# A change to a kernel

A Trainium2 kernel in raw Bass. Each change is traced through the code before it is run; then its result is given, and at the end why.

## The inputs

From the reference program:

~~~python
D_MODEL = 1024
BATCH = 1
SEQ = 512
DEPTH = 1
DEC_BATCH = 8
DEC_SEQ = 1
PAST_LEN = 256
PAGE_SIZE = 128
MIX_WIDTH = D_MODEL
SB_WIDTH = MIX_WIDTH // 2
SSM_WIDTH = MIX_WIDTH - SB_WIDTH
SB_HEAD_DIM = 64
SB_HEADS = SB_WIDTH // SB_HEAD_DIM
SB_BIAS_LO = -7.0
SB_BIAS_HI = -4.0
SSM_GROUP = 16
SSM_GROUPS = SSM_WIDTH // SSM_GROUP
SSM_STATE = 64
IN_WIDTH = 3 * SB_WIDTH + SSM_WIDTH
MEM_TOKENS = 256
MEM_HEADS = 4
MEM_HEAD_DIM = D_MODEL // MEM_HEADS
D_FF = ((8 * D_MODEL // 3 + 127) // 128) * 128
CONV_W = 3
BLOCK_Q = 128
EPS = 1e-6
DT_MIN = 1e-3
DT_MAX = 1e-1
kernel_name = "hymba_s5_stickbreaking_memxattn_convffn_step"
~~~

The reference program's inputs, by name, type and shape:

~~~text
x_prompt: float32 [1, 512, 1024]
x_sample: float32 [8, 1, 1024]
cache_sb_k: float32 [1, 20, 128, 8, 64]
cache_sb_v: float32 [1, 20, 128, 8, 64]
page_table: int32 [8, 2]
state_ssm_re: float32 [1, 8, 32, 64]
state_ssm_im: float32 [1, 8, 32, 64]
state_conv: float32 [1, 8, 2, 2816]
cache_mem_k: float32 [1, 8, 256, 4, 256]
cache_mem_v: float32 [1, 8, 256, 4, 256]
mem_prompt: float32 [1, 256, 1024]
g_mix: float32 [1, 1024]
w_in: float32 [1, 1024, 2048]
sb_bias: float32 [1, 8]
lam_re: float32 [1, 32, 64]
lam_im: float32 [1, 32, 64]
log_dt: float32 [1, 32]
b_re: float32 [1, 32, 64, 16]
b_im: float32 [1, 32, 64, 16]
c_re: float32 [1, 32, 16, 64]
c_im: float32 [1, 32, 16, 64]
d_skip: float32 [1, 512]
w_glu: float32 [1, 512, 512]
b_glu: float32 [1, 512]
g_sb_out: float32 [1, 512]
g_ssm_out: float32 [1, 512]
w_out: float32 [1, 1024, 1024]
g_mem_q: float32 [1, 1024]
g_mem_kv: float32 [1, 1024]
w_mq: float32 [1, 1024, 1024]
w_mk: float32 [1, 1024, 1024]
w_mv: float32 [1, 1024, 1024]
w_mo: float32 [1, 1024, 1024]
g_ffn: float32 [1, 1024]
w_gate: float32 [1, 1024, 2816]
w_up: float32 [1, 1024, 2816]
conv_w: float32 [1, 3, 2816]
conv_b: float32 [1, 2816]
w_down: float32 [1, 2816, 1024]
g_final: float32 [1024]
~~~

## The kernel

This version passes the check below. Parts that the changes do not touch are left out, as marked.

~~~python
from contextlib import ExitStack, contextmanager
import numpy as np
import concourse.bass as bass
from concourse import mybir
F32 = mybir.dt.float32
F32R = mybir.dt.float32r
I32 = mybir.dt.int32
ALU = mybir.AluOpType
ACT = mybir.ActivationFunctionType
AX = mybir.AxisListType
P = 128
D = 1024
KT = D // P
TP = 512
NS = 8
T = TP + NS
HALF = T // 2
EPS = 1e-6
SBW = 512
AT = SBW // P
HEADS = 8
DH = 64
PAGES = 2
PAIRS = 16
GP = 32
CH = 4
NCH = TP // CH
MT = 256
MH = 4
LANE = 32
# ... lines 31 to 34 left out
N_U, N_Q, N_K, N_V, N_MK, N_MV, N_OUT, N_MQ, N_MO, N_GU, N_DOWN, N_END = (
    0, 4, 8, 12, 16, 26, 34, 42, 50, 58, 102, 126)
MK_AT, GLU_AT = (16, 17, 19, 21, 22, 23, 24, 25), (18, 20)
MK_SLOT, GLU_SLOT = (16, 17, 20, 23, 24, 25, 26, 27), (18, 19, 21, 22)
# ... lines 39 to 43 left out
COL = {}
# ... lines 45 to 58 left out
        self.eng, self.sem, self.count = eng, sem, 0
# ... lines 60 to 70 left out
def build(nc, xT, memT, wblk, cols_d, bc_d, dskip_d, consts_d, pages_d, kpool, vpool, kmem, vmem,
# ... lines 72 to 75 left out
    def sem(name):
        return ctx.enter_context(nc.semaphore(name))
    def sbuf(where, name, shape, dt=F32):
        return where.enter_context(nc.sbuf_tensor(name, shape, dt))
    with ctx:
# ... lines 81 to 106 left out
        kT = sbuf(sbctx, "kT", [P, AT, T])
# ... lines 108 to 141 left out
        yT = cube(near, 5632, AT, T)
# ... lines 143 to 146 left out
        m_hi = sbuf(midctx, "m_hi", [P, KT, MT], F32R)
        m_lo = sbuf(midctx, "m_lo", [P, KT, MT], F32R)
        kpg = sbuf(midctx, "kpg", [P, 4, SBW])
        vpg = sbuf(midctx, "vpg", [P, 4, SBW])
        qdz = sbuf(midctx, "qdz", [P, AT, NS * LANE])
        az = sbuf(midctx, "az", [P, PAGES, NS, LANE])
        dz = sbuf(midctx, "dz", [P, 4, PAGES * NS * HEADS])
        dq = sbuf(midctx, "dq", [P, PAGES * P])
        midctx.close()
        qm = cube(near, 0, KT, T)
        prob = near[:, 4160:6208].rearrange("p (h q t) -> p h q t", h=2, q=4)
        probT = cube(near, 6208, 2, TP)
        drow = near[:, 7232:7488]
        stat = near[:, 7488:7512].rearrange("p (h s q) -> p h s q", h=2, s=3)
# ... lines 161 to 166 stand in the diff
        pz = vtok[:, :, :].rearrange("p a (c w) -> p (a c) w", w=LANE).rearrange(
            "p (t c) w -> p t c w", t=2)
        sbctx.close()
# ... lines 170 to 179 left out
        pj = ctx.enter_context(nc.psum_tensor("pj", [P, 4, 512], F32))
        aux = ctx.enter_context(nc.psum_tensor("aux", [P, 4, 512], F32))
# ... lines 182 to 191 left out
        kv_stored = sem("kv_stored")
# ... lines 193 to 196 left out
        block_done = sem("block_done")
        evacuated = sem("evacuated")
# ... lines 199 to 211 left out
        y_read = sem("y_read")
        dskip_loaded = sem("dskip_loaded")
        acc_added = sem("acc_added")
        stats_done = sem("stats_done")
# ... lines 216 to 245 left out
        y_done = sem("y_done")
# ... lines 247 to 249 left out
        qk_done = sem("qk_done")
# ... lines 251 to 260 left out
        o_read = sem("o_read")
# ... lines 262 to 274 left out
        da_ready = sem("da_ready")
        dav_pg = sem("dav_pg")
        dav_read = sem("dav_read")
# ... lines 278 to 283 stand in the diff
        smax_done = sem("smax_done")
        p_exp = sem("p_exp")
        p_ready = sem("p_ready")
# ... lines 287 to 311 left out
        def col(name, i=0, n=1):
            return cols[:, COL[name] + i:COL[name] + i + n]
# ... lines 314 to 317 left out
        def slot(e):
            return pj[:, 2 * (e % 2):2 * (e % 2) + 2, 0:HALF]
        def w_pair(n):
            if n == N_END - 2:
                return last_hi[:, :], last_lo[:, :]
            at_ = 0 if n == N_END - 1 else n % 2
# ... lines 324 to 326 left out
        def wait_low(eng, n, half=2):
# ... lines 328 to 356 left out
        def cache_part(c, at_):
            if c % 6 == 5:
                return cache_tail[at_ // D][:, at_ % D:at_ % D + MT]
            return caches[:, c % 6, at_:at_ + MT]
        def cache_count(c):
            return (32 if c % 6 == 5 else 16) * (c // 6 + 1)
        def page_of(m):
            c, t, s = m // 8, m // 4 % 2, m % 4
            return PAGES * (4 * c + s) + t
# ... lines 366 to 372 stand in the diff
        def wt_bank(g):
            return g if g < 4 else 2 + g % 2
        block = ctx.enter_context(nc.Block())
        @block.sync
        def _(sp_eng):
            eng = sp_eng
            def load_block(n):
                if n >= 4:
                    wait_low(eng, n - 4)
                eng.dma_start(w_raw[:, n % 4, :], wblk[WBLK.get(n, n)]).then_inc(raw_loaded[n % 4], 16)
            def load_blocks(first, last):
                with eng.Fori(0, (last - first) // 4) as i:
                    for s in range(4):
                        eng.wait_ge(lo_done, low_count(first + s - 4, 2) + i * 8)
                        eng.dma_start(w_raw[:, (first + s) % 4, :], wblk[i * 4 + (first + s)]).then_inc(
# ... lines 388 to 407 left out
            eng.wait_ge(evacuated, 16)
            eng.dma_start(k_out, kT[:, :, :]).then_inc(kv_stored, 16)
            eng.dma_start(v_out, vtok[:, :, :]).then_inc(kv_stored, 16)
            eng.wait_ge(vtail_read, 1)
            eng.dma_start(vs_out, vs).then_inc(kv_stored, 16)
# ... lines 413 to 417 left out
            eng.wait_ge(y_done, 5)
# ... lines 419 to 423 left out
            def load_values(m):
                n = page_of(m)
                load_page(n, value_slot(m), vpool, vpg_loaded[m % 8])
            for n in range(8):
                load_keys(n)
            for n in range(8, NS * PAGES):
                eng.wait_ge(dscore_pg, n - 7)
                load_keys(n)
# ... lines 432 to 447 stand in the diff
            eng.wait_ge(evacuated, N_OUT + 2)
            eng.dma_start(mk_out, mkT).then_inc(stored, 16)
            eng.dma_start(mv_out, mv).then_inc(stored, 16)
            eng.wait_ge(block_done, N_OUT)
# ... lines 452 to 459 left out
            eng.wait_ge(kv_stored, 16 * 3)
# ... lines 461 to 474 left out
            eng.wait_ge(kv_stored, 16 * 3)
            eng.wait_ge(stored, 16 * 21)
        @block.gpsimd
        def _(pool):
            order = Order(pool, pool_order)
            def low(n, i=0):
                pool.wait_ge(hi_done, n + 1 + i * 4)
                hi, lo = w_pair(n)
                for part in (slice(0, 512), slice(512, 1024)):
                    nc.gpsimd.tensor_tensor(lo[:, part], w_raw[:, n % 4, part], hi[:, part].bitcast(F32),
                                            ALU.subtract).then_inc(lo_done, 1)
# ... lines 486 to 500 left out
            pool.wait_ge(y_done, 5)
            pool.wait_ge(evacuated, 8)
# ... lines 503 to 506 left out
            nc.gpsimd.tensor_copy(slots[DH:P, :, :, 15], qT[DH:P, :, TP:T]).then_inc(qdz_ready, 1)
# ... lines 508 to 513 left out
        def _(pe):
# ... lines 515 to 528 left out
            def ready(n, e, i=0):
                wait_low(pe, n, 1)
                if e >= 2:
                    pe.wait_ge(evacuated, e - 1 + i * 4)
            def project(n, e, split_from=None, order=range(KT), passing=False):
                ready(n, e)
                for at_, kt in enumerate(order):
                    if split_from is not None:
                        pe.wait_ge(h_split, split_from + at_ + 1)
# ... lines 538 to 544 left out
                ins.then_inc(block_done, 1)
            def project_by_half(n, e):
# ... lines 547 to 558 left out
                ins.then_inc(block_done, 1)
            def feature_sums(bank, widths):
                at_ = 0
# ... lines 562 to 566 left out
            for kt in range(KT):
# ... lines 568 to 573 left out
                if kt == KT - 1:
                    ins.then_inc(block_done, 1)
# ... lines 576 to 582 left out
            def turn_channels():
# ... lines 584 to 586 left out
                for a in range(AT):
                    for q in range(4):
                        moving = uT[:, a, 0:TP].rearrange("p (c j) -> p j c", j=CH)
# ... lines 590 to 602 left out
            def group(q):
                return slice(GP * q, GP * (q + 1))
# ... lines 605 to 656 left out
            def value_block(n):
# ... lines 658 to 683 left out
                ins.then_inc(block_done, 1)
# ... lines 685 to 714 left out
            def ssm_out_prompt(a, steps=range(CH)):
                if steps[0] == 0:
                    if a == 0:
                        pe.wait_ge(vtail_read, 1)
                        pe.wait_ge(states_done, 4)
                        pe.wait_ge(mt_built, 1)
                    if a == 1:
                        pe.wait_ge(evacuated, 16)
                    if a >= 2:
                        pe.wait_ge(y_read, a - 1)
                bank = y_bank(a)
                for i in steps:
                    if a == 0:
                        pe.wait_ge(q_built, i + 1)
                    for q in range(4):
                        k = 4 * a + q
                        pe.matmul(bank[group(q), P * i:P * (i + 1)], mt[:, k, group(i)], u2[:, k, :],
                                  start=(i == 0), stop=False, skip_group_check=True)
                    for term in range(2):
                        for q in range(4):
                            k = 4 * a + q
                            stationary, moving = ((qre[:, k, i, :], ere), (qim[:, k, i, :], eim))[term]
                            ins = pe.matmul(bank[group(q), P * i + 1:P * (i + 1)], stationary,
                                            moving[:, k, 0:NCH - 1], start=False,
                                            stop=(i == CH - 1 and term == 1), skip_group_check=True)
# ... lines 740 to 753 stand in the diff
            def scores(h):
                pair, r0 = h // 2, DH * (h % 2)
                if h == 0:
                    pe.wait_ge(evacuated, 12)
                    pe.wait_ge(v_read, 4)
                    pe.wait_ge(vs_read, 1)
                if h == 1:
                    pe.wait_ge(evacuated, 16)
                if h >= 2:
                    pe.wait_ge(a_exp, h - 1)
                for i in range(4):
                    pe.matmul(at(h, i, P * i), kT[r0:r0 + DH, pair, P * i:P * (i + 1)],
                              qT[r0:r0 + DH, pair, P * i:TP], start=(i < 3), stop=False,
# ... lines 767 to 770 left out
                ins.then_inc(qk_done, 1)
# ... lines 772 to 779 left out
            def values(pair):
                pe.wait_ge(a_exp, 2 * pair + 2)
                if pair == 0:
                    pe.wait_ge(y_read, 3)
                else:
# ... lines 785 to 790 stand in the diff
                        ins = pe.matmul(o_bank[r0:r0 + DH, P * i:TP], vtok[:, i, DH * h:DH * (h + 1)],
                                        sp_at(h, i, P * i), start=(i == 0), stop=(i == 3), skip_group_check=True)
                ins.then_inc(av_done, 1)
            def decode_scores(n):
                b, t = n // PAGES, n % PAGES
                pe.wait_ge(kpg_loaded[n % 8], 16 * (n // 8 + 1))
                for pair in range(AT):
                    at_ = LANE * b + 14 - 2 * b
                    ins = pe.matmul(pj[LANE * pair:LANE * (pair + 1), 3, P * t:P * (t + 1)],
                                    qdz[:, pair, at_:at_ + LANE], key_slot(n)[:, P * pair:P * (pair + 1)],
                                    start=(n == 0), stop=(n == NS * PAGES - 1), skip_group_check=True)
                ins.then_inc(dscore_pg, 1)
            def decode_values(g):
# ... lines 804 to 807 left out
                for s in range(4):
                    flat = az[:, t].rearrange("p b w -> p (b w)")
                    at_ = LANE * (4 * c + s) + 8 - 8 * c
                    ins = pe.matmul(aux[LANE * s:LANE * (s + 1), 1, :], flat[:, at_:at_ + LANE],
                                    value_slot(4 * g + s), start=(g == 0), stop=(g == 3), skip_group_check=True)
                ins.then_inc(dav_pg, 1)
            def turn_decode():
                pe.wait_ge(dq_copied, 1)
                pe.wait_ge(a_exp, HEADS - 1)
# ... lines 817 to 819 left out
            def cumulate_decode():
                pe.wait_ge(dsp_ready, 1)
                W = NS * HEADS
# ... lines 823 to 827 left out
            def memory_sums():
                pe.wait_ge(acc_added, 4)
                pe.wait_ge(o_read, 1)
                pe.matmul(o_bank[:, 0:MT], ones, acc[:, 0:MT], start=True, stop=False)
                pe.matmul(o_bank[:, 0:MT], ones, acc[:, MT:2 * MT], start=False, stop=True).then_inc(stats_done, 1)
            pe.wait_ge(never_built, 1)
# ... lines 834 to 840 stand in the diff
            scores(0)
            value_block(N_V + 3)
            ssm_out_prompt(0)
# ... lines 844 to 871 stand in the diff
            def memory_keys(m):
                n, e = MK_AT[m], MK_SLOT[m]
                ready(n, e)
                for kt in range(KT):
# ... lines 876 to 880 left out
                    ins = three([(slot(e)[:, 0, 0:MT], hi, lo, m_hi[:, kt, :], m_lo[:, kt, :])],
                                kt == 0, kt == KT - 1)
                ins.then_inc(block_done, 1)
            def gate_columns(g):
                n = GLU_AT[g]
                wait_low(pe, n, 1)
                for j in range(2):
                    e = GLU_SLOT[2 * g + j]
                    pe.wait_ge(evacuated, e - 1)
                    for kt in range(AT):
                        if g + j == 0:
                            pe.wait_ge(y_split, kt + 1)
                        if (j, kt) == (0, 2):
                            second_half(n)
                        hi, lo = (w[:, j * P:(j + 1) * P] for w in weight(n, kt, 2 * P))
# ... lines 896 to 902 stand in the diff
            memory_keys(1)
            gate_columns(0)
            memory_keys(2)
# ... lines 906 to 913 left out
            feature_sums(2, (HALF, HALF)).then_inc(stats_done, 1)
# ... lines 915 to 925 left out
            for pair in range(4):
                pe.wait_ge(evacuated, N_MV + (1, 2, 4, 6)[pair])
                for part in range(2):
# ... lines 929 to 938 left out
                    ins.then_inc(block_done, 1)
                if pair == 0:
                    pe.wait_ge(acc_added, 12)
                    pe.wait_ge(dav_read, 1)
                    feature_sums(0, (HALF, HALF)).then_inc(stats_done, 1)
# ... lines 944 to 951 left out
            feature_sums(0, (HALF, HALF)).then_inc(stats_done, 1)
            for s in range(1, 8):
                project(N_MQ + s, N_MQ + 2 + s)
            def mem_scores(h):
                if h == 0:
                    pe.wait_ge(evacuated, N_MO + 2)
# ... lines 958 to 968 left out
            def window(f, b):
                at_ = LANE * b + NS - 1 - b
# ... lines 971 to 980 left out
            def memory_decode_values(b):
                pe.wait_ge(cache_loaded[(NS + b) % 6], cache_count(NS + b))
                for t in range(2):
                    flat = pz[:, t].rearrange("p c w -> p (c w)")
                    for h in range(MH):
                        at_ = LANE * (MH * b + h) + NS - 1 - b
# ... lines 987 to 1070 left out
        def _(act):
# ... lines 1072 to 1079 left out
            def square(src, width, j, i=0, per=0):
                if not (isinstance(j, int) and j == 0):
                    act.wait_ge(acc_added, j + i * per)
                nc.scalar.activation(sq[:, 0:width], src, ACT.Square).then_inc(sq_ready, 1)
# ... lines 1084 to 1096 left out
            nc.scalar.activation(sm[:, 8, :], col("log_dt", 0, PAIRS), ACT.Exp).then_inc(dt_done, 1)
# ... lines 1098 to 1141 left out
            nc.scalar.activation(rinv_col[0:NS, 4:5], aux[0:NS, 3, 4:5], ACT.Copy).then_inc(rc_copied, 1)
            def copy_weights(g):
                act.wait_ge(wt_turned, g + 1)
                w2 = (w2re, w2im)[g % 2]
                nc.scalar.activation(w2[:, 4 * (g // 2):4 * (g // 2) + 4, :].rearrange("p k s -> p (k s)"),
                                     aux[:, wt_bank(g), :], ACT.Copy).then_inc(w2_copied, 1)
# ... lines 1148 to 1151 left out
            nc.scalar.activation(ere, ere, ACT.Sin, scale=-2.0 * PI_IN, bias=HALF_PI).then_inc(e_done, 1)
# ... lines 1153 to 1156 left out
            nc.scalar.activation(kernel_cols, aux[:, 2, :], ACT.Copy).then_inc(kernel_copied, 1)
# ... lines 1158 to 1167 left out
            def copy_sample_states(part):
                act.wait_ge(vs_strips, part + 1)
                nc.scalar.activation(vs_cols[part], aux[:, 2, :], ACT.Copy).then_inc(vs_copied, 1)
# ... lines 1171 to 1175 left out
            def read_values(pair):
                act.wait_ge(block_done, N_V + 2 * pair + 2)
# ... lines 1178 to 1182 left out
                ins.then_inc(evacuated, 2)
# ... lines 1184 to 1188 left out
            def soft(h):
# ... lines 1190 to 1192 left out
                nc.scalar.activation(run, run, ACT.Ln, bias=1.0).then_inc(soft_log, 1)
            def read_y(a):
                act.wait_ge(y_done, a + 1)
                nc.scalar.activation(yT[:, a, 0:TP].rearrange("p (c i) -> p i c", i=CH),
                                     y_bank(a).rearrange("p (i c) -> p i c", i=CH), ACT.Copy).then_inc(y_read, 1)
            def square_memory(j):
                square(memx[:, 2 * j:2 * j + 2, :].rearrange("p a t -> p (a t)"), 2 * MT, j)
            def high_memory(first, last):
                for kt in range(first, last):
                    act.wait_ge(m_scaled, kt + 1)
                    nc.scalar.activation(m_hi[:, kt, :], memx[:, kt, :], ACT.Copy).then_inc(m_hi_done, 1)
            act.wait_ge(q_built, CH - 1)
            act.wait_ge(vtail_done, 1)
            nc.scalar.activation(vs, aux[0:NS, 3, :], ACT.Copy, scale=rinv_col[0:NS, 4:5]).then_inc(vtail_read, 1)
# ... lines 1207 to 1215 left out
            for h in range(HEADS):
                act.wait_ge(cum_done, h + 1)
                for src, run in spans(h):
                    ins = nc.scalar.activation(run, src, ACT.Exp, bias=col("sb_bias", h))
                ins.then_inc(a_exp, 1)
                if h < 2:
                    read_y(h + 1)
# ... lines 1223 to 1233 stand in the diff
                    soft(h + 2)
                if h == 6:
                    act.wait_ge(dscore_pg, NS * PAGES)
                    nc.scalar.activation(dq[:, :], pj[:, 3, 0:PAGES * P], ACT.Copy).then_inc(dq_copied, 1)
# ... lines 1238 to 1240 left out
            nc.scalar.activation(dz[:, 1, :], dz[:, 1, :], ACT.Ln, bias=1.0).then_inc(dsoft_log, 1)
            for a in range(AT):
                nc.scalar.activation(yT[:, a, :], yT[:, a, :], ACT.Gelu_apprx_tanh).then_inc(gelu_done, 1)
                act.wait_ge(gelu_done, a + 1)
                nc.scalar.activation(h_hi[:, AT + a, :], yT[:, a, :], ACT.Copy).then_inc(y_hi_done, 1)
# ... lines 1246 to 1273 stand in the diff
            high(27)
            act.wait_ge(dav_read, 1)
            for a in range(AT):
                square(osb[:, a, :], T, 8 + a)
            for s in range(8):
                kt = (AT + s) % KT
                act.wait_ge(mix_scaled, s + 1)
                src = yT if kt >= AT else osb
                nc.scalar.activation(h_hi[:, kt, :], src[:, kt % AT, :], ACT.Copy).then_inc(h_hi_done, 1)
                high(N_MV + 2 + s)
                if s == 1:
                    act.wait_ge(mix_scaled, AT)
                    root(3, halves(rinv[:, :]), sums01, SBW)
            def residual(base, j0, group, gain, passed):
                for s in range(8):
# ... lines 1289 to 1293 left out
                    act.wait_ge(evacuated, base + 3 + s)
# ... lines 1295 to 1302 left out
            def mem_exp(h):
# ... lines 1304 to 1306 left out
                for qt in range(4):
                    nc.scalar.activation(prob[:, h % 2, qt, :],
                                         aux[:, 2 * (h % 2) + qt // 2, MT * (qt % 2):MT * (qt % 2 + 1)], ACT.Exp,
                                         bias=stat[:, h % 2, 0, qt:qt + 1],
# ... lines 1311 to 1316 left out
            for h in range(MH):
                for kt in range(2):
                    act.wait_ge(pt_done, 2 * h + kt + 1)
                    nc.scalar.activation(probT[:, kt, :], pj[:, 0, :], ACT.Copy).then_inc(pt_copied, 1)
                    if h + kt == 0:
                        act.wait_ge(dp_turned, 1)
                        act.wait_ge(z_cleared, 1)
                        nc.scalar.activation(pz.rearrange("p t (b h) w -> p t h b w", h=MH)[:, :, :, :, NS - 1],
                                             pj[:, 2, 0:2 * P].rearrange("p (t h r) -> p t h r", t=2, h=MH)
                                             [:, :, :, 0:NS], ACT.Copy).then_inc(dp_copied, 1)
                if h + 2 < MH:
                    mem_exp(h + 2)
                if h == MH - 1:
                    act.wait_ge(cache_used, 2 * NS)
                    nc.scalar.activation(drow[:, :], pj[:, 1, 0:MT], ACT.Copy).then_inc(do_rows, 1)
                act.wait_ge(o_done, h + 1)
                nc.scalar.activation(h_hi[:, 2 * h:2 * h + 2, 0:TP], pj[:, 2:4, :], ACT.Copy).then_inc(o_hi, 1)
            act.wait_ge(do_turned, 1)
            do_tiles = aux[:, 0, 0:2 * P].rearrange("p (d h r) -> p h d r", d=2, h=MH)[:, :, :, 0:NS]
            nc.scalar.activation(h_hi[:, :, TP:T].rearrange("p (h d) b -> p h d b", d=2), do_tiles,
                                 ACT.Copy).then_inc(do_hi, 1)
            residual(N_MO, 20, 5, "g_ffn", KT - 1)
            for i in range(FT // 2):
                for c in range(2):
                    n = N_GU + 2 * c
                    high(n + 2, i)
                    act.wait_ge(evacuated, n + 3 + i * 4)
                    nc.scalar.activation(gate_keep[:, i * 2 + c, :], gate[:, c, TP:T + 2], ACT.Copy)
                    act.wait_ge(a_split, c + i * 2)
                    nc.scalar.activation(conv[:, c, :], gate[:, c, 2:T + 2], ACT.Identity,
                                         scale=cols[:, bass.ds(i * 2 + (COL["conv_w2"] + c), 1)],
                                         bias=cols[:, bass.ds(i * 2 + (COL["conv_b"] + c), 1)]
# ... lines 1349 to 1352 left out
                    act.wait_ge(evacuated, n + 4 + i * 4)
                    nc.scalar.activation(a_hi[:, i * 2 + c, :], conv[:, c, :], ACT.Copy).then_inc(a_hi_done, 1)
            nc.scalar.preload_act_table_set("natural_log_exp_and_others")
            for m in range(KT - 1):
                for c in range(3):
                    high(N_DOWN + 3 * m + c + 2)
                act.wait_ge(evacuated, N_DOWN + 3 + m)
                square(x[:, m, :], T, 28 + m)
            high(N_END - 1)
            for a in range(2):
                act.wait_ge(evacuated, N_DOWN + 2 + KT + a)
# ... lines 1364 to 1368 left out
        def _(dve):
            order = Order(dve, dve_order)
            tt, ts, stt = nc.vector.tensor_tensor, nc.vector.tensor_scalar, nc.vector.scalar_tensor_tensor
            def add_square(j, first, width=T, group=0, i=0, per=0):
                dve.wait_ge(sq_ready, j + 1 + i * per)
                if first:
                    if group:
                        dve.wait_ge(stats_done, group - 1)
                    nc.vector.tensor_copy(acc[:, 0:width], sq[:, 0:width]).then_inc(acc_added, 1)
                else:
                    dve.wait_ge(acc_added, j + i * per)
                    tt(acc[:, 0:width], acc[:, 0:width], sq[:, 0:width], ALU.add).then_inc(acc_added, 1)
            def split_low(kt, gain, at_):
                dve.wait_ge(h_hi_done, at_)
                stt(out=h_lo[:, kt, :], in0=x[:, kt, :], scalar=col(gain, kt), in1=h_hi[:, kt, :].bitcast(F32),
                    op0=ALU.mult, op1=ALU.subtract).then_inc(h_split, 1)
            def inverted(group):
                dve.wait_ge(root_done, group + 1)
            def low(n):
                dve.wait_ge(hi_done, n + 1)
                tt(w_lo[:, n % 2, :], w_raw[:, n % 4, :], w_hi[:, n % 2, :].bitcast(F32), ALU.subtract).then_inc(
                    dve_lo, 1)
# ... lines 1391 to 1476 left out
            def read_inputs(a):
                dve.wait_ge(block_done, a + 1)
                tt(halves(uT[:, a, :]), slot(a), halves(rinv[:, :]), ALU.mult).then_inc(evacuated, 1)
# ... lines 1480 to 1482 left out
            def output_gain(i):
                lre, lim, nlre, nlim = (wide(r) for r in (2 * i, 2 * i + 1, 34 + 2 * i, 35 + 2 * i))
                cre, cim = cmat[:, 0], cmat[:, 1]
                qr, qi = qre[:, :, i, :], qim[:, :, i, :]
                tt(qr, cre, lre, ALU.mult)
                order.done(tt(q_tmp[i], cim, lim, ALU.mult))
                order.done(tt(qr, qr, q_tmp[i], ALU.subtract))
                tt(qi, cim, nlre, ALU.mult)
                order.done(tt(q_tmp[i], cre, nlim, ALU.mult))
                tt(qi, qi, q_tmp[i], ALU.add).then_inc(q_built, 1)
                dve.wait_ge(q_built, i + 1)
# ... lines 1494 to 1509 left out
            def project_read(n):
                dve.wait_ge(block_done, n + 1)
                if n < N_K:
                    stt(out=halves(qT[:, n - N_Q, :]), in0=slot(n), scalar=DH ** -0.5, in1=halves(rinv[:, :]),
                        op0=ALU.mult, op1=ALU.mult).then_inc(evacuated, 1)
                else:
                    tt(halves(kT[:, n - N_K, :]), slot(n), halves(rinv[:, :]), ALU.mult).then_inc(evacuated, 1)
# ... lines 1517 to 1535 left out
            def rotate(b):
                dve.wait_ge(v_done, b + 1)
                if b == 0:
                    dve.wait_ge(e_done, 1)
                    dve.wait_ge(kernel_done, 1)
                vr, nvi = aux[:, 0, :], aux[:, 1, :]
                er, ei = pairs_of(ere, b), pairs_of(eim, b)
                sr, nsi = states_of(sre, b), states_of(sim, b)
                tt(sr, vr, er, ALU.mult)
                tt(tmp[:, 0, :], nvi, ei, ALU.mult)
                tt(nsi, nvi, er, ALU.mult)
                tt(tmp[:, 1, :], vr, ei, ALU.mult).then_inc(v_read, 1)
                dve.wait_ge(v_read, b + 1)
                tt(sr, sr, tmp[:, 0, :], ALU.subtract)
                order.done(tt(nsi, nsi, tmp[:, 1, :], ALU.add))
            def scan(b):
                sr, nsi = states_of(sre, b), states_of(sim, b)
                for r in range(4):
                    c = slice(NCH * r, NCH * (r + 1))
                    r4 = v(23)[:, 4 * b + r:4 * b + r + 1].broadcast_to([P, NCH])
                    nc.vector.tensor_tensor_scan(sr[:, c], r4, sr[:, c], 0.0, ALU.mult, ALU.add)
                    ins = nc.vector.tensor_tensor_scan(nsi[:, c], r4, nsi[:, c], 0.0, ALU.mult, ALU.add)
                order.done(ins)
# ... lines 1559 to 1579 left out
            output_gain(1)
            low(8)
            rotate(0)
            scan(0)
            turn_back(0)
            project_read(N_Q + 3)
            low(9)
# ... lines 1587 to 1594 stand in the diff
            turn_back(1)
            low(12)
            project_read(N_K + 2)
            rotate(2)
            low(13)
            scan(2)
            project_read(N_K + 3)
            turn_back(2)
            low(14)
            sample_update()
            rotate(3)
            low(15)
            scan(3)
            turn_back(3)
            dve.wait_ge(states_done, 4)
            nc.vector.tensor_copy(ssm_out[:, 0, :, NS:NS + 1], ere[:, :, NCH - 1:NCH]).then_inc(ssm_out_done, 1)
            nc.vector.tensor_copy(ssm_out[:, 1, :, NS:NS + 1], eim[:, :, NCH - 1:NCH]).then_inc(ssm_out_done, 1)
            order.done(ts(cap[:, :], col("sb_bias", 0, HEADS), -1.0, 40.0, ALU.mult, ALU.add))
            def read_pair(pair):
                dve.wait_ge(av_done, pair + 1)
                nc.vector.tensor_copy(osb[:, pair, 0:TP], o_bank).then_inc(o_read, 1)
            def cap_scores(h):
                dve.wait_ge(qk_done, h + 1)
# ... lines 1618 to 1622 left out
            def scale_memory(first, last):
# ... lines 1624 to 1630 left out
            def read_keys(m):
                dve.wait_ge(block_done, MK_AT[m] + 1)
                nc.vector.tensor_copy(mkT[:, m, :], slot(MK_SLOT[m])[:, 0, 0:MT]).then_inc(evacuated, 1)
            def split_y(first, last):
                for a in range(first, last):
                    dve.wait_ge(y_hi_done, a + 1)
                    tt(h_lo[:, AT + a, :], yT[:, a, :], h_hi[:, AT + a, :].bitcast(F32), ALU.subtract).then_inc(
                        y_split, 1)
            def gate_y(first, last):
                for m in range(first, last):
                    dve.wait_ge(sig_done, m + 1)
                    tt(halves(yT[:, m, :]), slot(GLU_SLOT[m]), halves(yT[:, m, :]), ALU.mult).then_inc(evacuated, 1)
            def scale_y(first, last):
                for s in range(first, last):
                    stt(out=yT[:, s, :], in0=yT[:, s, :], scalar=col("g_ssm", s), in1=rinv[:, :],
                        op0=ALU.mult, op1=ALU.mult).then_inc(mix_scaled, 1)
            cap_scores(0)
            output_gain(3)
            for h in range(HEADS):
                if h >= 1:
                    cap_scores(h)
                if h == 1:
                    add_square(0, True, 2 * MT)
# ... lines 1654 to 1661 stand in the diff
                    nc.vector.tensor_reduce(sel[:, :, :].rearrange("p s c -> p (s c)"),
                                            ident.rearrange("p (m h) -> p m h", h=HEADS),
                                            AX.X, ALU.add).then_inc(masks_ready, 1)
                if h == 5:
# ... lines 1666 to 1672 left out
                for src, run in spans(h):
                    ins = stt(out=run, in0=src, scalar=col("sb_bias", h), in1=run, op0=ALU.add, op1=ALU.max)
                ins.then_inc(soft_done, 1)
                dve.wait_ge(soft_done, h + 1)
# ... lines 1677 to 1682 stand in the diff
            for t in range(PAGES):
                ins = tt(dz[:, 0, :].rearrange("p (t b a e) -> p t b a e", t=PAGES, b=NS, e=2)[:, t],
                         aux[:, 1, P * t:P * (t + 1)].rearrange("p (a r e) -> p r a e", a=AT, e=2)[:, 0:NS],
                         bias, ALU.add)
# ... lines 1687 to 1691 left out
            read_pair(3)
            read_keys(0)
            split_y(0, 2)
            dve.wait_ge(dcum_done, 1)
            tt(dz[:, 2, :], dz[:, 0, :], aux[:, 0, 2 * P:3 * P], ALU.add).then_inc(da_arg, 1)
# ... lines 1697 to 1709 stand in the diff
            scale_y(0, 2)
            read_keys(6)
            scale_y(2, 4)
            dve.wait_ge(dav_pg, 4)
            dve.wait_ge(masks_ready, 1)
            tt(az[:, :, :, :].rearrange("p t b w -> p (t b w)").rearrange("p (h d) -> p h d", h=HEADS),
               aux[:, 1, :].rearrange("p (h d) -> p h d", h=HEADS),
               hmask[:, :].unsqueeze(2).broadcast_to([P, HEADS, DH]), ALU.mult).then_inc(dmask_ready, 1)
            read_keys(7)
            dve.wait_ge(dx_done, 1)
            nc.vector.tensor_copy(osb[:, :, TP:T], aux[:, 1, 0:AT * NS].rearrange("p (a b) -> p a b", b=NS)
# ... lines 1721 to 1723 left out
            for s in range(8):
# ... lines 1725 to 1730 left out
                if s % 2 == 1:
                    pair = s // 2
                    dve.wait_ge(block_done, N_MV + s + 1)
                    nc.vector.tensor_copy(mv[:, :, 2 * P * pair:2 * P * (pair + 1)],
                                          pj[:, 2 * (pair % 2), :].rearrange("p (t c) -> p t c", t=2)
                                          ).then_inc(evacuated, 2)
# ... lines 1737 to 1739 left out
            def residual(base, group, j0, gain, at_):
                for s in range(8):
# ... lines 1742 to 1744 left out
                    dve.wait_ge(block_done, base + s + 1)
                    tt(halves(x[:, s, :]), slot(s), halves(x[:, s, :]), ALU.add).then_inc(evacuated, 1)
# ... lines 1747 to 1756 left out
            with dve.Fori(0, 2) as i:
                for s in range(4):
                    dve.wait_ge(block_done, N_MQ + s + 1 + i * 4)
                    stt(out=halves(qm[:, i * 4 + s, :]), in0=slot(s), scalar=(D // MH) ** -0.5,
                        in1=halves(rinv[:, :]), op0=ALU.mult, op1=ALU.mult).then_inc(evacuated, 1)
            dve.wait_ge(evacuated, N_MO + 2)
# ... lines 1763 to 1774 left out
            def mem_norm(h):
                dve.wait_ge(p_exp, 4 * (h + 1))
                order.done(nc.vector.reciprocal(stat[:, h % 2, 2, :], stat[:, h % 2, 1, :]))
                tt(prob[:, h % 2], prob[:, h % 2],
                   stat[:, h % 2, 2, :].unsqueeze(2).broadcast_to([P, 4, MT]), ALU.mult).then_inc(p_ready, 1)
# ... lines 1780 to 1784 left out
            nc.vector.tensor_reduce(dstat[:, 0:1], pj[:, 3, 0:MT], AX.X, ALU.max, negate=True).then_inc(
# ... lines 1786 to 1805 left out
            with order.loop(FT // 2, 4) as i:
                for c in range(2):
# ... lines 1808 to 1811 left out
                    dve.wait_ge(block_done, N_GU + 2 * c + 1 + i * 4)
                    tt(halves(gate[:, c, 2:T + 2]), slot(0), halves(rinv[:, :]), ALU.mult).then_inc(evacuated, 1)
# ... lines 1814 to 1820 left out
                    stt(out=conv[:, c, 0:TP], in0=gate[:, c, 0:TP], scalar=tap("conv_w0"),
                        in1=conv[:, c, 0:TP], op0=ALU.mult, op1=ALU.add).then_inc(conv_done, 1)
                    dve.wait_ge(ff_gelu, c + 1 + i * 2)
                    order.done(tt(conv[:, c, :], conv[:, c, :], rinv[:, :], ALU.mult))
                    dve.wait_ge(block_done, N_GU + 2 * c + 2 + i * 4)
                    tt(halves(conv[:, c, :]), slot(1), halves(conv[:, c, :]), ALU.mult).then_inc(evacuated, 1)
# ... lines 1827 to 1829 left out
            for m in range(KT - 1):
                dve.wait_ge(block_done, N_DOWN + 3 * m + 3)
                tt(halves(x[:, m, :]), slot(N_DOWN + 2 + m), halves(x[:, m, :]), ALU.add).then_inc(evacuated, 1)
# ... lines 1833 to 1936 left out
~~~

## The check

Each version is built for the chip and then run in the instruction-level simulator with its race detector on. The run must end, and the outputs must be finite and agree with the reference within bounds. A version can fail by a data race, a semaphore race, a deadlock, NaN or inf, wrong values, a read of memory that it has not written, or a refusal by the build. The simulator fills memory that was never written with NaN and refuses most reads of bytes that still belong to an earlier tile.

## Change 1, to the kernel above

~~~diff
--- before.py
+++ after.py
@@ -161,6 +161,7 @@
         dstat = near[:, 7512:7516]
         caches = sbuf(xctx, "caches", [P, 5, 2 * D])
         xctx.close()
+        value_tail = kT[:, :, :].rearrange("p a t -> p (a t)")
         cache_tail = [t[:, :, :].rearrange("p a t -> p (a t)")[:, 4 * LANE * NS:4 * LANE * NS + D] for t in (qT, kT)]
         qz = [t[:, :, :].rearrange("p a t -> p (a t)")[:, 0:4 * LANE * NS].rearrange(
             "p (f c) -> p f c", f=4) for t in (qT, kT)]
@@ -278,6 +279,7 @@
         m_scaled = sem("m_scaled")
         m_hi_done = sem("m_hi_done")
         m_split = sem("m_split")
+        gate_done = sem("gate_done")
         sig_done = sem("sig_done")
         mix_scaled = sem("mix_scaled")
         s_done = sem("s_done")
@@ -366,7 +368,9 @@
         def key_slot(n):
             return (kpg if n % 8 < 4 else vpg)[:, n % 4, :]
         def value_slot(m):
-            return (vpg if m // 4 % 2 == 0 else kpg)[:, m % 4, :]
+            if m // 4 == 2:
+                return value_tail[:, SBW * (m % 4):SBW * (m % 4 + 1)]
+            return (kpg if m // 4 == 1 else vpg)[:, m % 4, :]
         o_bank = aux[:, 3, :]
         def y_bank(a):
             return (aux, pj)[a % 2][:, 3, :]
@@ -432,16 +436,18 @@
             eng.wait_ge(dscore_pg, NS * PAGES)
             for m in range(8):
                 load_values(m)
-            for n in range(22, 26):
+            load_block(22)
+            eng.wait_ge(kv_stored, 16 * 3)
+            eng.wait_ge(qk_done, HEADS)
+            for m in range(8, 12):
+                load_values(m)
+            for n in range(23, 26):
                 load_block(n)
             eng.wait_ge(dav_pg, 1)
-            for m in range(8, 12):
+            for m in range(12, 16):
                 load_values(m)
             load_block(26)
             load_block(27)
-            eng.wait_ge(dav_pg, 2)
-            for m in range(12, 16):
-                load_values(m)
             load_blocks(28, 40)
             load_block(40)
             load_block(41)
@@ -740,14 +746,15 @@
                 if steps[-1] == CH - 1:
                     ins.then_inc(y_done, 1)
             def ssm_out_samples():
-                pe.wait_ge(y_read, AT)
+                pe.wait_ge(o_read, 1)
                 for a in range(AT):
                     for term in range(3):
                         for q in range(4):
                             k = 4 * a + q
                             stationary = (qre[:, k, 0, :], qim[:, k, 0, :], mt[:, k, 0:GP])[term]
                             moving = (h0(0, k), h0(1, k), u_first[:, k, :])[term]
-                            ins = pe.matmul(pj[group(q), 3, NS * a:NS * (a + 1)], stationary, moving,
+                            at_ = MT + NS * a
+                            ins = pe.matmul(o_bank[group(q), at_:at_ + NS], stationary, moving,
                                             start=(a == 0 and term == 0), stop=(a == 3 and term == 2),
                                             skip_group_check=True)
                 ins.then_inc(y_done, 1)
@@ -785,6 +792,7 @@
                     pe.wait_ge(o_read, pair)
                 if pair == 1:
                     pe.wait_ge(root_done, 2)
+                    pe.wait_ge(y_read, AT + 1)
                 for i in range(4):
                     for h in (2 * pair, 2 * pair + 1):
                         r0 = DH * (h % 2)
@@ -834,7 +842,7 @@
             pe.wait_ge(consts_rounded, 1)
             def decode_pages(first, last):
                 if first == 0:
-                    pe.wait_ge(y_read, AT + 1)
+                    pe.wait_ge(y_read, AT)
                     pe.wait_ge(qdz_ready, 1)
                 for n in range(first, last):
                     decode_scores(n)
@@ -844,28 +852,31 @@
             scores(1)
             cumulate(0)
             ssm_out_prompt(1)
+            ssm_out_prompt(2, range(0, 1))
             scores(2)
             cumulate(1)
-            ssm_out_prompt(2)
+            ssm_out_prompt(2, range(1, CH))
+            ssm_out_prompt(3, range(0, 1))
             scores(3)
             cumulate(2)
             values(0)
-            ssm_out_prompt(3, range(0, 1))
+            ssm_out_prompt(3, range(1, 2))
             scores(4)
             cumulate(3)
-            ssm_out_prompt(3, range(1, CH))
+            ssm_out_prompt(3, range(2, CH))
+            ssm_out_samples()
             memory_sums()
             scores(5)
             cumulate(4)
             values(1)
-            ssm_out_samples()
+            decode_pages(0, 3)
             scores(6)
             cumulate(5)
-            decode_pages(0, 8)
+            decode_pages(3, 10)
             scores(7)
             cumulate(6)
             values(2)
-            decode_pages(8, NS * PAGES)
+            decode_pages(10, NS * PAGES)
             cumulate(7)
             turn_decode()
             values(3)
@@ -896,7 +907,7 @@
                         ins = three([(slot(e)[:, a, :], hi, lo, halves(h_hi[:, AT + kt, :])[:, a, :],
                                       halves(h_lo[:, AT + kt, :])[:, a, :]) for a in range(2)],
                                     kt == 0, kt == AT - 1)
-                ins.then_inc(block_done, 1)
+                    ins.then_inc(*((gate_done, 1), (block_done, 1))[j])
             pe.wait_ge(a_exp, HEADS)
             memory_keys(0)
             cumulate_decode()
@@ -1223,11 +1234,11 @@
                     square_memory(h + 2)
                 if h == 3:
                     read_y(3)
+                    act.wait_ge(y_done, AT + 1)
+                    nc.scalar.activation(yT[:, :, TP:T],
+                                         o_bank[:, MT:MT + AT * NS].rearrange("p (a b) -> p a b", a=AT),
+                                         ACT.Copy).then_inc(y_read, 1)
                     root(1, rinv_m, o_bank[:, 0:MT], D)
-                if h == 4:
-                    act.wait_ge(y_done, AT + 1)
-                    nc.scalar.activation(yT[:, :, TP:T], pj[:, 3, 0:AT * NS].rearrange("p (a b) -> p a b", a=AT),
-                                         ACT.Copy).then_inc(y_read, 1)
                 if h == 5:
                     high_memory(0, 4)
                 if h + 2 < HEADS:
@@ -1246,28 +1257,36 @@
                 if a == 1:
                     high(18)
             high(19)
-            def gates(first, last):
-                for m in range(first, last):
+            def open_gate(m):
+                if m % 2 == 0:
+                    act.wait_ge(gate_done, m // 2 + 1)
+                else:
                     act.wait_ge(block_done, GLU_AT[m // 2] + 1)
-                    nc.scalar.activation(slot(GLU_SLOT[m]), slot(GLU_SLOT[m]), ACT.Sigmoid,
-                                         bias=col("b_glu", m)).then_inc(sig_done, 1)
+                nc.scalar.activation(slot(GLU_SLOT[m]), slot(GLU_SLOT[m]), ACT.Sigmoid,
+                                     bias=col("b_glu", m)).then_inc(sig_done, 1)
+            nc.scalar.preload_act_table_set("sigmoid_and_others")
+            open_gate(0)
             high(20)
-            gates(0, 2)
+            open_gate(1)
+            act.wait_ge(evacuated, GLU_SLOT[0] + 1)
+            square(yT[:, 0, :], T, 4)
             high(21)
+            open_gate(2)
+            act.wait_ge(evacuated, GLU_SLOT[1] + 1)
+            square(yT[:, 1, :], T, 5)
             high(22)
-            gates(2, 4)
+            open_gate(3)
             nc.scalar.preload_act_table_set("natural_log_exp_and_others")
             act.wait_ge(da_arg, 1)
             act.wait_ge(az_cleared, 1)
             nc.scalar.activation(az[:, :, :, :].rearrange("p t b w -> p (t b) w")[:, :, 8:16],
                                  dz[:, 2, :].rearrange("p (c h) -> p c h", h=HEADS), ACT.Exp).then_inc(da_ready, 1)
             high(23)
+            act.wait_ge(evacuated, GLU_SLOT[2] + 1)
+            square(yT[:, 2, :], T, 6)
             act.wait_ge(evacuated, GLU_SLOT[3] + 1)
-            square(yT[:, 0, :], T, 4)
-            square(yT[:, 1, :], T, 5)
+            square(yT[:, 3, :], T, 7)
             high(24)
-            square(yT[:, 2, :], T, 6)
-            square(yT[:, 3, :], T, 7)
             root(2, halves(rinv[:, :]), sums23, SBW)
             high(25)
             high(26)
@@ -1587,8 +1606,8 @@
             add_skip()
             project_read(N_K)
             output_gain(2)
+            rotate(1)
             low(10)
-            rotate(1)
             scan(1)
             low(11)
             project_read(N_K + 1)
@@ -1654,8 +1673,6 @@
                     add_square(1, False, 2 * MT)
                 if h in (2, 3):
                     add_square(h, False, 2 * MT)
-                if h >= 3 and h % 2 == 1:
-                    read_pair((h - 3) // 2)
                 if h == 4:
                     dve.wait_ge(consts_rounded, 1)
                     nc.vector.tensor_reduce(hmask[:, :], ident.rearrange("p (m h) -> p h m", h=HEADS), AX.X, ALU.add)
@@ -1677,6 +1694,8 @@
                 nc.vector.tensor_copy(sp_hi(h), sp[:, h % 4, :]).then_inc(sp_hi_done, 1)
                 dve.wait_ge(sp_hi_done, h + 1)
                 tt(sp_lo[:, h % 4, :], sp[:, h % 4, :], sp_hi(h).bitcast(F32), ALU.subtract).then_inc(sp_split, 1)
+                if h >= 3 and h % 2 == 1:
+                    read_pair((h - 3) // 2)
             dve.wait_ge(dq_turned, 1)
             bias = col("sb_bias", 0, HEADS).rearrange("p (a e) -> p a e", e=2).unsqueeze(1).broadcast_to(
                 [P, NS, AT, 2])
@@ -1697,13 +1716,13 @@
             read_keys(1)
             split_y(2, 4)
             gate_y(0, 2)
+            add_square(4, True, T, 2)
             read_keys(2)
+            add_square(5, False, T, 2)
             gate_y(2, 4)
             read_keys(3)
-            add_square(4, True, T, 2)
-            add_square(5, False, T, 2)
+            add_square(6, False, T, 2)
             read_keys(4)
-            add_square(6, False, T, 2)
             add_square(7, False, T, 2)
             read_keys(5)
             inverted(2)
~~~

### Trace

1. Hunks, in order.
- `value_tail`: flat alias of `kT`, 4×520 = 2080 floats per partition.
- New semaphore `gate_done`.
- `value_slot`: group 0 in `vpg`, 1 in `kpg`, 2 in `value_tail`, 3 in `vpg`.
- SP: loads 8–11 move ahead of blocks 23–25, behind `kv_stored` 48 and `qk_done` 8; loads 12–15 behind `dav_pg` 1; the `dav_pg` 2 wait is removed.
- `ssm_out_samples`: writes `o_bank` (aux bank 3) columns 256–287, waits `o_read` 1 instead of `y_read` 4.
- `values(1)`: added wait `y_read` 5.
- `decode_pages`: waits `y_read` 4.
- PE order: `ssm_out_prompt(2)` and `(3)` split and started earlier; samples before `memory_sums`; decode pages split 3/7/6.
- `gate_columns`: `gate_done` at j=0, `block_done` at j=1.
- ACT: the sample copy moves to h==3 and reads `o_bank`; `open_gate`; squares 4–7 interleaved.
- DVE: `rotate(1)` before `low(10)`; `read_pair` moved to the end of the trip; `add_square` 4–6 moved.

2. Value slots. Group 2 spans 4×512 = 2048 ≤ 2080 floats, in bounds. Is `kT` still read when the loads land? `k_out` is covered by `kv_stored` 48, the sum of all three printed stores. `scores(7)` is the last printed reader and gives `qk_done` 8. Group 3 overwrites `vpg` after `dav_pg` 1, when group 0's matmuls on `vpg` are complete. `decode_values(g)` reads `value_slot(4*g+s)`, the same map, after the loads.
Semaphores: m=8..11 increment `vpg_loaded[0..3]`, the same as m=0..3. Before the change the second load was issued only after `dav_pg` 1, so the wait for 16 had been passed. Now m=0 and m=8 can both be in flight, with no wait between them that follows completion of m=0. The Trainium skill, "DMA: Bandwidth & Descriptors", states that with two DMAs in flight on one semaphore a wait can pass on the later one's increments. Likewise m=12..15 share `vpg_loaded[4..7]` with m=4..7 and are now issued after `dav_pg` 1. The waits of `decode_values` (804–807) are left out. On the printed lines this is a semaphore race, late in the run: after `dscore_pg` 16.

3. `ssm_out_prompt(2)`, first step earlier. Bank `y_bank(2)` is aux bank 3; wait `y_read` 1 comes from `read_y(0)`, not printed in the head loop, so its place is in left-out lines (1207–1215). If it follows `soft(1)` there is no dependence on `scores(2)`. Between step 0 and steps 1–3 stand `scores(2)` and `cumulate(1)`; their banks come from `at` and `spans`, left out. Reads follow `y_done`, which counts 1, 2, 3, 4 for a=0..3 as before.

4. `ssm_out_prompt(3, range(0,1))` waits `y_read` 2: `read_y(1)` at ACT h=0, needing `cum_done` 1 and `y_done` 2, both issued earlier on PE. No cycle. Bank is pj bank 3; `read_y(1)` has drained it. `start=(i == 0)` clears the bits once; later steps use other columns. `values(0)` waits `y_read` 3 (`read_y(2)` at h=1, `y_done` 3 issued before), closing aux bank 3.

5. `ssm_out_samples` waits `o_read` 1. `read_pair(0)` now stands at the end of DVE trip h=3, after `sp_split` 4; it needs `av_done` 1, and `values(0)` precedes. Trip 3 needs `qk_done` 4, `soft(3)` (ACT h=1), and `add_square(3)`, which needs `square_memory(3)` at ACT h=1. All reachable. So the matmuls follow the DVE read of the bank. The first four (a=0, term 0) carry `start`, one per quadrant; a=1..3 overwrite cleared columns 264–287. Values are right. `y_done` becomes 5.

6. Directly after it on PE: `memory_sums()`. Its waits are `acc_added` 4 and `o_read` 1. Both are already met: `add_square(3)` precedes `read_pair(0)` on DVE. It therefore issues at once two matmuls into `o_bank[:, 0:MT]`, all 128 partitions of aux bank 3, with a 256-column moving operand each.

7. ACT at h==3: `read_y(3)` (gives `y_read` 4), then `act.wait_ge(y_done, AT + 1)`, then the copy of `o_bank[:, MT:MT + AT * NS]`, columns 256–287 of aux bank 3. Does anything hold this read until the sums are done? `y_done` 5 is attached to the last sample matmul, which precedes the sums. `stats_done` is attached to the second sum matmul; the wait on it can only be in `root(1, ...)`, which stands after the copy. Does anything hold the sums until the read is done? They do not wait on `y_read` 5; that wait is in `values(1)`, later. Earlier ACT waits in this trip are `cum_done` 4 and `y_done` 4, both from PE instructions before the samples. So a TensorE write and a ScalarE read of one bank and the same quadrants are unordered. The Trainium skill, "PSUM — Partial Sum Buffer", states that two engines in one bank × quadrant collide even on disjoint columns. Before the change the samples lay in pj bank 3 and the only ACT access near the sums was `root(1)`. This is a PSUM bank conflict, missing an order on every schedule. The data in 256–287 survive the `start=True`, which clears bits only.

8. `values(1)` waits `o_read` 1, `root_done` 2 and `y_read` 5: both ACT reads of the bank are complete before it writes. `decode_pages(0, 3)` waits `y_read` 4, the read of pj bank 3 by `read_y(3)`, its last reader now. `scores(6)` between pages: banks left out; `scores(7)` splits the group too. Key loads n≥8 wait `dscore_pg` n−7: page 9 needs 2, page 15 needs 8; satisfied in PE order. Pool and SP wait `y_done` 5, met earlier than before.

9. `read_pair(1)` at end of h=5 needs `av_done` 2; `values(1)` follows `cumulate(4)`, needing `sp_split` 5 at most. `values(2)` waits `o_read` 2. The chain closes for h=7 the same way with `av_done` 3.

10. Gates. `block_done` still rises once per block; `gate_done` reaches 1, 2. `open_gate(0)` works on slot 18 (pj banks 0–1) while PE writes slot 19 (banks 2–3). `open_gate(2)`: slot 21 against 22, again distinct. `evacuated` counts: keys(0) 17, keys(1) 18, gates 19, 20, keys(2) 21, gates 22, 23, matching `GLU_SLOT + 1` = 19, 20, 22, 23. `square` 4 waits `acc_added` 4; DVE `add_square(4)` waits `sq_ready` 5 after `gate_y(0, 2)`, which needs `sig_done` 2, given before `square` 4. `add_square(5)` needs `square` 5, behind `open_gate(2)`, which needs `gate_done` 2; that matmul waits `evacuated` 20 and block 20, `high(20)` earlier. No cycle. `gate_y(2, 4)` needs `open_gate(3)`: PE j=1 waits `evacuated` 21, from `read_keys(2)` before `add_square(5)`. Closed.

11. `rotate(1)` ahead of `low(10)`: it waits `v_done` 2. Whether that PE work stands behind block 10 lies in left-out lines.

12. Weighing. The unordered pair of steps 6–7 exists on every schedule and is reached at head 3 of the attention loop, well before the value loads. The shared `vpg_loaded` counts of step 2 come later and rank second. No deadlock follows from the printed lines. The forecast is a data race, a bank conflict on aux bank 3 between `memory_sums` and the ScalarE copy of the sample outputs.

Verdict before the run: it fails with a data race (chance of passing: 22 in 100).

### Result

The version failed with a data race.

~~~text
PsumBankConflict: PSUM bank conflict (core 0): Activation READ(aux) and the earlier PE WRITE(aux) both use PSUM bank 7, partitions 0-31, and nothing orders them: the earlier instruction is PE instruction #1411 and engine Activation is only synchronized with PE instructions through #1409.
Prior Instruction I-2421 :  PE Matmult out=[dt.float32@aux_set+1536:[[2048, 128], [1, 256]]] in=[dt.float32@acc_set+256:[[520, 128], [1, 256]], dt.float32@consts_set+384:[[512, 128], [1, 128]]] start_tensor_calc=False stop_tensor_calc=True tile_size=(128, 128) tile_position=(0, 0)  update:S[stats_done]++1
Current Instruction I-8383 : ACT Activation wait:S[y_done]>=5 out=[dt.float32@near_set+6144:[[7712, 128], [520, 4], [1, 8]]] in=[dt.float32@aux_set+1792:[[2048, 128], [1, 32]], 0, 1, 0] func=ActivationFunctionType.Copy  update:S[y_read]++1
~~~

## Trying a fix

Steps 6–7 found it: PE #1411 is the second `memory_sums` matmul, and `y_done` 5 covers PE only through #1409, the last sample matmul. The sums must wait for `y_read` 5. The patch also closes the `vpg_loaded` reuse of step 2.

~~~diff
--- before.py
+++ after.py
@@ -427,4 +427,6 @@
                 load_page(n, key_slot(n), kpool, kpg_loaded[n % 8])
             def load_values(m):
+                if m >= 8:
+                    eng.wait_ge(vpg_loaded[m % 8], 16)
                 n = page_of(m)
                 load_page(n, value_slot(m), vpool, vpg_loaded[m % 8])
@@ -837,4 +839,5 @@
                 pe.wait_ge(acc_added, 4)
                 pe.wait_ge(o_read, 1)
+                pe.wait_ge(y_read, AT + 1)
                 pe.matmul(o_bank[:, 0:MT], ones, acc[:, 0:MT], start=True, stop=False)
                 pe.matmul(o_bank[:, 0:MT], ones, acc[:, MT:2 * MT], start=False, stop=True).then_inc(stats_done, 1)
~~~

The copy needs only `y_done` 5 and `cum_done` 4, both from earlier PE work, so the new wait closes no cycle and orders the sums after the read. Each second value load now follows the full 16 of the first on its semaphore. The open risk is a left-out access to `kT`, such as the clear of `qz` or a cache load, that does not follow `decode_values(2)`. Chance of passing: 62 in 100.

The patched version passed the check.

The pass confirms that the wait on `y_read` 5 removes the conflict; the patched version was not run on a chip. It cures the fault and gives up the overlap of the sums with the copy. The same wait in `values(1)` is now redundant. The `vpg_loaded` hunk guesses at left-out waits in `decode_values` and was not tested alone. "needs only" covers the waits of one trip: the copy also stands behind ScalarE's earlier work, which has waits of its own, such as the one on `acc_added` in `square`.

## Why change 1 failed

The rule that decides the case comes from the Trainium skill, "PSUM — Partial Sum Buffer": two engines that access one bank × quadrant at the same time collide, even on disjoint columns. Before the change the samples lay in `pj` bank 3, so their copy never touched the sums' bank.

A chip would be harmed whenever the two overlap: that page reports a collision error and mostly wrong data for the reader (not run).

The trace in hindsight. The forecast was right, by the real cause. Step 7 decided it, and step 6 prepared it.

Step 2 overreached: "On the printed lines this is a semaphore race". The waits in `decode_values` and the body of `load_page`, which bear on it, are left out. The failing run stopped at head 3, before these loads, and the patched version adds waits there, so neither run shows such a race.

Steps 3, 8 and 11 rested on left-out lines; step 7 inferred the wait inside `root(1, ...)`, which is also unprinted. The pass of the patched version clears the doubts of steps 3, 8 and 11 for the simulator.

To carry over. When a change moves a small matmul output into spare columns of a PSUM bank that another matmul group also writes, list every TensorE write to that bank issued after the increment the reader waits on. Each that touches the reader's quadrants must be ordered against the ScalarE or VectorE read, since disjoint columns of one bank × quadrant still collide. One wait before the first of them can order them all, as it does here.
